# A change to a kernel

A Trainium2 kernel in raw Bass. Each change is traced through the code before it is run; then its result is given, and at the end why.

## The inputs

From the reference program:

~~~python
D_MODEL = 1024
BATCH = 1
SEQ = 1024
DEPTH = 1
MIX_WIDTH = D_MODEL
HG_HEADS = 4
HG_DK = 128
HG_DV = 128
HG_KEY_WIDTH = HG_HEADS * HG_DK
HG_VAL_WIDTH = HG_HEADS * HG_DV
HG_CHUNK = 64
ATT_HEADS = 8
ATT_KV_HEADS = 2
ATT_GROUP = ATT_HEADS // ATT_KV_HEADS
ATT_HD = 64
ATT_Q_WIDTH = ATT_HEADS * ATT_HD
ATT_KV_WIDTH = ATT_KV_HEADS * ATT_HD
WINDOW = 128
ATT_BLOCK = 128
HG_COLS = 2 * HG_KEY_WIDTH + 2 * HG_VAL_WIDTH
ATT_COLS = ATT_Q_WIDTH + 2 * ATT_KV_WIDTH
IN_COLS = HG_COLS + ATT_COLS
D_FF = 2816
CONV_W = 3
EPS = 1e-6
POOL_WINDOWS = (2, 4, 8, 16)
N_POOL_GROUPS = len(POOL_WINDOWS)
POOL_GROUP_DIM = D_MODEL // 8
POOL_W = N_POOL_GROUPS * POOL_GROUP_DIM
FOX_HEADS = 8
FOX_HEAD_DIM = 64
FOX_W = FOX_HEADS * FOX_HEAD_DIM
Q_BLOCK = 128
OFF_POOL = 0
OFF_Q = OFF_POOL + POOL_W
OFF_K = OFF_Q + FOX_W
OFF_V = OFF_K + FOX_W
OFF_F = OFF_V + FOX_W
OFF_GP = OFF_F + FOX_HEADS
OFF_GF = OFF_GP + D_MODEL
IN_W = OFF_GF + D_MODEL
N_MEM = 256
X_HEADS = 4
def setup_inputs(seed=0):
    out = dict(first_inputs(seed))
    for name, value in second_inputs(seed + 1).items():
        if name != "x":
            out[name + "_2"] = value
    return out
def setup_inputs(seed=0):
    import zlib
    import numpy as np
    out = dict(_drawn_inputs(seed))
    spreads = {}
    factors = {'b_attn': 3.208,
     'hg_norm_w': 4.715,
     'sinks': 8.0,
     'norm_ffn_w': 3.562,
     'conv_b': 4.933,
     'conv_b_2': 8.0}
    for name, (base, spread) in spreads.items():
        noise = np.random.default_rng([zlib.crc32(name.encode()), seed]).standard_normal(out[name].shape)
        drawn = base * np.exp(spread * noise) if base else spread * noise
        out[name] = __import__('jax').numpy.asarray(drawn.astype(out[name].dtype))
    for name, factor in factors.items():
        out[name] = (out[name] * factor).astype(out[name].dtype)
    return out
~~~

## The kernel

This version passes the check below. Parts that the changes do not touch are left out, as marked.

~~~python
from contextlib import ExitStack
import concourse.bass as bass
from concourse import mybir
F32 = mybir.dt.float32
F32R = mybir.dt.float32r
BF16 = mybir.dt.bfloat16
I32 = mybir.dt.int32
U8 = mybir.dt.uint8
ALU = mybir.AluOpType
ACT = mybir.ActivationFunctionType
AX = mybir.AxisListType
P = 128
# ... lines 13 to 15 left out
HALF = 512
# ... lines 17 to 23 left out
HG = 4
LEVELS = 7
# ... lines 26 to 87 left out
def program(nc, a, out):
# ... lines 89 to 102 left out
    with ExitStack() as ctx:
# ... lines 104 to 131 left out
        lvl = sb("lvl", [P, LEVELS, P], U8)
# ... lines 133 to 154 left out
        zq1 = dram("zq1", (HG * P, T))
        zf1 = dram("zf1", (HG * P, T))
        zg1 = dram("zg1", (HG * P, T))
# ... lines 158 to 582 left out
        class Join(Stage):
# ... lines 584 to 593 left out
            def tile(self, pe, n):
# ... lines 595 to 600 left out
                if n == 0:
                    pe.wait_ge(*first.lo(1))
                    pe.wait_ge(*first.o_lo(HG - 1))
# ... lines 604 to 1241 left out
                load_acts(2)
                load_acts(3)
                if self.second:
                    residual(0, 1)
                    residual(1, 1)
                    residual(1, 0)
                    residual(0, 0)
                load_acts(4)
                load_acts(5)
                load_rows(2)
                store_acts(FG - 1)
                for n in range(3, self.CHUNKS):
                    load_rows(n)
                    if n + 3 < self.CHUNKS:
                        load_acts(n + 3)
                    if not self.second and 4 <= n < 8:
                        residual(n % 2, n // 2 - 2)
                sp.wait_ge(*self.rows_ready(self.CHUNKS))
            def gpsimd(self, pool):
                def units(c):
                    order = self.unit_order(c)
                    def high(j):
                        pool.wait_ge(*self.operand_free(c, j))
                        if j in self.SUMS:
                            pool.wait_ge(*self.w_sum(4 * c + self.SUMS[j]))
                        else:
                            pool.wait_ge(*self.strip_loaded[c % 2](16 * (c // 2) + 16))
                        pool.tensor_copy(self.operand(WH, c, j), self.operand_raw(c, j)).then_inc(self.w_hi.sem, 1)
                    def low(j):
                        pool.wait_ge(*self.w_hi(self.unit(c, j)))
                        if j in (1, 2):
                            pool.wait_ge(*self.w_sum(4 * c + (2 if j == 1 else 4)))
                        pool.tensor_tensor(self.operand(WL, c, j), self.operand_raw(c, j), self.operand(WH, c, j).bitcast(F32), ALU.subtract)\
                            .then_inc(self.w_low.sem, 1)
                    if c == 0:
                        for j in order:
                            low(j)
                        return
                    high(order[0])
                    for i in range(1, 7):
                        high(order[i])
                        low(order[i - 1])
                    low(order[6])
                def rows(n):
                    slot = self.SLOTS[n % 3]
                    pool.wait_ge(*self.rows_loaded[n % 2](16 * (n // 2) + 16))
                    if n == 0:
                        pool.wait_ge(*self.product(2 * self.GROUPS - 2, 4))
                    elif n < 3:
                        pool.wait_ge(*self.product(2 * self.GROUPS - 1, 4 if slot else 3))
                    else:
                        pool.wait_ge(*self.chunk_done(n - 3))
                    for j in range(5):
                        if j < 4:
                            cols = slice(j * HALF, (j + 1) * HALF)
                            pool.tensor_copy(wh[slot][:, cols], raw[n % 2][:, cols]).then_inc(self.rows_hi.sem, 1)
                        if j:
                            cols = slice((j - 1) * HALF, j * HALF)
                            pool.wait_ge(*self.rows_hi(4 * n + j))
                            ins = pool.tensor_tensor(wl[slot][:, cols], raw[n % 2][:, cols], wh[slot][:, cols].bitcast(F32), ALU.subtract)
                    ins.then_inc(self.rows_ready.sem, 1)
                for c in range(2 * self.GROUPS):
                    units(c)
                for n in range(self.CHUNKS):
                    rows(n)
            def held(self):
                return {self.SLOTS[n % 3]: self.chunk_done(n) for n in range(self.CHUNKS - 3, self.CHUNKS)}
        class First(Stage):
            follows = True
            CHUNKS = (("v", 0, "in1_v_mk", 0), ("mk", 0, "in1_v_mk", 1), ("mk", 1, "mem", 0), ("mv", 0, "mem", 1), ("mv", 1, "mem_g", 0),
                      ("g", 0, "mem_g", 1), ("f", 1, "in1_fq2", 0), ("q", 1, "in1_fq2", 1), ("v", 1, "in1_vg2", 0), ("g", 1, "in1_vg2", 1),
                      ("a", 0, "in1_a_kv", 0), ("kv", 0, "in1_a_kv", 1), ("a", 1, "in1_a2", 0))
            AHEAD = 8
            STEPS = 9
            HEADS_AT = (9, 11, 13)
            def __init__(self, name, enter):
                self.enter = enter
                super().__init__(name)
            @staticmethod
            def parts(what):
# ... lines 1322 to 1328 stand in the diff
                self.n = n
                self.h_full, self.h_done = c("project_full", 4), c("project_z_done", 4)
                self.q_full, self.q_done = c("projecttokens_full", n), c("projecttokens_free", n)
                self.zst = [c(f"project_z_stored{j}", 16 * uses) for j, uses in enumerate((2, 2, 11, 10))]
                release("in1_fq", 0, self.h_full, 2, 0)
                release("in1_fq", 1, self.h_full, 4, 0)
                at = 0
                for what, _, seg, pos in self.CHUNKS:
                    at += self.parts(what)
                    release(seg, pos, self.q_full, at, 0)
                self.m_full, self.m_hi, self.m_lo = c("half_acc1", KT), c("half_hi0", KT), c("half_lo0", KT)
                per_head = {"f_loaded": 16, "q_loaded": 16, "v_loaded": 16, "g_loaded": 16, "fk": 2, "scan": 8, "dd": 14, "ex": 7, "mr": 7, "pl": 8, "pr": 8, "e0": 2}
                def s(what):
                    return c("hgrn_" + what, HG * per_head.get(what, 1))
                self.f_loaded, self.q_loaded, self.v_loaded, self.g_loaded = s("f_loaded"), s("q_loaded"), s("v_loaded"), s("g_loaded")
                self.fk, self.lnf, self.scan = s("fk"), s("lnf"), s("scan")
                self.dd, self.ex, self.mr, self.pl, self.pr = s("dd"), s("ex"), s("mr"), s("pl"), s("pr")
                self.e0, self.q0, self.de, self.ke, self.ee = s("e0"), s("q0"), s("de"), s("ke"), s("ee")
                self.tk, self.kc, self.kv, self.st, self.oo = s("tk"), s("kc"), s("kv"), s("st"), s("oo")
                self.vt, self.vc = s("vt"), s("vc")
                self.sq, self.ss, self.l2, self.r2, self.n1, self.n2, self.hi, self.lo = (
                    s(x) for x in ("sq", "ss", "l2", "r2", "n1", "n2", "hi", "lo"))
                self.o_stored, self.o_loaded = s("o_stored"), s("o_loaded")
                def x(j):
                    return XTf[:, j * T:(j + 1) * T]
                self.q, self.v, self.b, self.k, self.KE, self.KET, self.o = (x(j) for j in range(7))
                self.v_odd = self.v.rearrange("p (c a n) -> p c a n", a=2, n=P)[:, :, 1, :]
                self.vt_bank = PS[:, 6, :].rearrange("p (c n) -> p c n", n=P)
                self.E = [x(7), sc(T, T)]
                self.M = [sc(5 * T, T), sc(2 * T, T)]
                self.ST, self.Q0, self.S = sc(0, T), sc(3 * T, T), sc(4 * T, T)
                self.F = self.E[1]
                self.R = self.S
                self.ends = sm[:, 0:NBLK]
                self.g, self.f = aHf[:, 0, :], aHf[:, 1, :]
                self.level = [PS[:, 4, :], PS[:, 5, :]]
                self.w_loaded = [c("attend_loaded0", 64), c("attend_loaded1", 64)]
                self.wV_turned, self.wV_ready, self.o_hi, self.o_lo = c("hgrn_wV_turned", 1), c("hgrn_wV_ready", 1), s("o_hi"), s("o_lo")
                self.s_full, self.m_ready, self.e_done = c("attend_s_full", 16), c("attend_m_ready", 16), c("attend_exp_done", 16)
                self.mx, self.inv, self.p_ready = c("attend_mx", 16), c("attend_inv", 32), c("attend_den", 32)
# ... lines 1369 to 1375 stand in the diff
                self.vz_done = self.q_done(36)
                self.wP = [self.E[1], self.M[1], self.ST]
                self.wPT = [[sc((3 + j) * T + i * HALF, HALF) for i in range(2)] for j in range(2)]
            def lower(self, l):
                return self.M[l % 2][:, 0:HALF]
            def upper(self, l):
                return self.M[l % 2][:, HALF:T]
            def first_tiles(self, pe):
                for h in range(2):
                    for pos in range(2):
                        if h == 0:
                            pe.wait_ge(w_ready[pos], use("in1_fq", pos, 0) + 2)
                        H, L = weights(pos, KT)
                        for k in range(KT):
                            if pos == 0:
                                pe.wait_ge(*self.enter.lo[h](max(k + 1, 4) if h else k + 1))
                            half_tiles(pe, H, L, (0, 1), k, KT, h, (4 * pos + h, 4 * pos + 2 + h), self.h_full if h else None)
                            if h == 0:
                                self.enter.between(pe, pos, k)
            def products(self, pe):
                n = 0
                for what, _, seg, pos in self.CHUNKS:
                    slot = segments[seg][1][pos][0]
                    pe.wait_ge(w_ready[slot], use(seg, pos, 0) + 2)
                    H, L = weights(slot, KT)
                    for part in range(self.parts(what)):
                        pe.wait_ge(*(self.q_done(n - 1) if n >= 2 else self.h_done(1)))
                        bank = PS[:, n % 2, :]
                        tokens, u = (), (UH, UL)
                        if what == "v":
                            tokens = (2 * part, 2 * part + 1)
                        elif what == "mv":
                            tokens, u = (0, 1), UM
                            pe.wait_ge(*self.m_lo(KT))
                        if what == "mk":
                            pe.wait_ge(*self.m_lo(KT))
                            for f in range(2):
                                for k in range(KT):
                                    for j, (w, x) in enumerate(((H, UM[0]), (H, UM[1]), (L, UM[0]))):
                                        mm = pe.matmul(bank[:, f * MEM:(f + 1) * MEM], w[:, k, f * P:(f + 1) * P], x[:, k, :],
                                                       start=(k == 0 and j == 0), stop=(k == KT - 1 and j == 2))
                        elif not tokens:
                            f, h = part // 2, part % 2
                            for k in range(KT):
                                for j, (w, x) in enumerate(((H, UH), (H, UL), (L, UH))):
                                    mm = pe.matmul(bank, w[:, k, f * P:(f + 1) * P], x[:, k, half(h)],
                                                   start=(k == 0 and j == 0), stop=(k == KT - 1 and j == 2))
                        for y, t in enumerate(tokens):
                            out = bank[:, y * CH:(y + 1) * CH]
                            for k in range(KT):
                                for j, (w, x) in enumerate(((H, u[0]), (L, u[0]), (H, u[1]))):
                                    mm = pe.matmul(out, x[:, k, t * P:(t + 1) * P], w[:, k, :],
                                                   start=(k == 0 and j == 0), stop=(k == KT - 1 and j == 2))
                        mm.then_inc(self.q_full.sem, 1)
                        n += 1
                        yield
            def memory_tiles(self, pe):
                pe.wait_ge(*self.enter.by_dve(6))
                for k in range(KT):
                    if k in (0, 2, 4):
                        pe.wait_ge(*self.h_done(k // 2 + 2))
                    if k >= 6:
                        pe.wait_ge(*self.m_lo(k - 5))
                    for b in range(2):
                        tr = pe.transpose(self.memory_tile(k)[:, b * P:(b + 1) * P], MN[:, b, k * P:(k + 1) * P], ident[:])
                    tr.then_inc(self.m_full.sem, 1)
            def memory_tile(self, k):
                return PS[:, 2 + k % 6, 0:MEM]
            def sums(self, pe, h):
                pe.wait_ge(*self.sq(h + 1))
                pe.wait_ge(*self.kc(h + 1))
                if h == HG - 1:
                    pe.wait_ge(*self.wV_ready(1))
                for x in range(2):
                    mm = pe.matmul(pair(1)[:, half(x)], ones[:], self.o[:, half(x)], start=True, stop=True)
                mm.then_inc(self.ss.sem, 1)
            def head_step(self, pe, h, p):
                def c(t, n):
                    return t[:, n * P:(n + 1) * P]
                if p == 0:
                    pe.wait_ge(*self.fk(h * 2 + 2))
                    pe.wait_ge(*self.q_loaded(h * 16 + 16))
                    if h:
                        pe.wait_ge(*self.kc(h))
                    else:
                        pe.wait_ge(*self.m_lo(KT))
                    for n in range(NBLK):
                        mm = pe.matmul(c(pair(1), n), c(self.k, n), c(self.q, n), start=True, stop=True)
                    mm.then_inc(self.pl.sem, 1)
                if 1 <= p <= LEVELS:
                    l = p - 1
                    pe.wait_ge(*self.mr(h * LEVELS + (l + 1)))
                    if l >= 2:
                        pe.wait_ge(*self.pr(h * 8 + l))
                    for i in range(NBLK // 2):
                        mm = pe.matmul(c(self.level[l % 2], i), c(self.lower(l), i), c(self.upper(l), i), start=True, stop=True)
                    mm.then_inc(self.pl.sem, 1)
                if p == 1 and h:
                    pe.wait_ge(*self.pr(h * 8 + 1))
                    self.sums(pe, h - 1)
                if p == 3:
                    pe.wait_ge(*self.ke(h + 1))
                    pe.wait_ge(*(self.l2(h) if h else self.pr(1)))
                    for n in range(NBLK):
                        mm = pe.transpose(c(pair(1), n), c(self.KE, n), ident[:])
                    mm.then_inc(self.tk.sem, 1)
                if p == 4:
                    pe.wait_ge(*self.v_loaded(h * 16 + 16))
                    if h:
                        pe.wait_ge(*self.n1(h))
                    pe.matmul(self.vt_bank, turned_ident, self.v_odd, start=True, stop=True).then_inc(self.vt.sem, 1)
                if p == 6:
                    pe.wait_ge(*self.kc(h + 1))
                    pe.wait_ge(*self.vc(h + 1))
                    for n in range(NBLK):
                        mm = pe.matmul(c(pair(3), n), c(self.KET, n), c(self.v, n), start=True, stop=True)
                    mm.then_inc(self.kv.sem, 1)
                if p == 8:
                    pe.wait_ge(*self.pr(h * 8 + 8))
                    pe.wait_ge(*self.st(h * 7 + 7))
                    pe.wait_ge(*self.q0(h + 1))
                    for n in range(NBLK):
                        mm = pe.matmul(c(pair(3), n), c(self.v, n), c(self.ST, n), start=True, stop=n == 0)
# ... lines 1499 to 1505 stand in the diff
                return (0, 1) if b == 0 else (b - 1, 2)
            def turn_values(self, pe):
                pe.wait_ge(*self.vz_done)
                pe.wait_ge(*self.kc(HG))
                for n in range(NBLK):
                    mm = pe.transpose(pair(1)[:, n * P:(n + 1) * P], self.vz[:, n * P:(n + 1) * P], ident[:])
                mm.then_inc(self.wV_turned.sem, 1)
            def window(self, pe, products):
                def scores(u):
                    g, b = u // 8, u % 8
                    k0, nk = self.window_keys(b)
                    if b == 0:
                        pe.wait_ge(*self.w_loaded[g](64))
                    if u == 0:
                        pe.wait_ge(*self.pr(HG * 8))
                    elif u <= self.SPREAD:
                        pe.wait_ge(*self.mx(u))
                    elif u == self.SPREAD + 1:
                        pe.wait_ge(*self.q_done(self.n))
                    else:
                        pe.wait_ge(*self.mx(u - 1))
                    for i in range(4):
                        r, t = i // 2, i % 2
                        rows = slice(r * 64, (r + 1) * 64)
                        mm = pe.matmul(self.scores_at(u)[:, i * CH:i * CH + nk * P], self.wQ[2 * g + t][rows, b * P:(b + 1) * P],
                                       self.wK[g][rows, k0 * P:(k0 + nk) * P], start=True, stop=True)
                    mm.then_inc(self.s_full.sem, 1)
                def turn(u):
                    k0, nk = self.window_keys(u % 8)
                    pe.wait_ge(*self.p_ready(2 * u + 2))
                    pe.wait_ge(*(self.pt_done(u) if u >= 1 else self.l2(HG)))
                    for j in range(nk):
                        for i in range(4):
                            tr = pe.transpose(PS[:, 2 + j, i * P:(i + 1) * P], self.wP[u % 3][:, i * CH + j * P:i * CH + (j + 1) * P], ident[:])
                    tr.then_inc(self.pt_full.sem, 1)
                def values(u):
                    g, b = u // 8, u % 8
                    k0, nk = self.window_keys(b)
                    pe.wait_ge(*self.pt_done(u + 1))
                    if u == 0:
                        pe.wait_ge(*self.wV_ready(1))
                    pe.wait_ge(*(self.wo_lo(u - 1) if u >= 2 else self.n1(HG)))
                    for r in range(2):
                        for j in range(nk):
                            mm = pe.matmul(PS[r * 64:(r + 1) * 64, 6 + u % 2, 0:CH], self.wV[:, (k0 + j) * P + g * 64:(k0 + j) * P + (g + 1) * 64],
                                           self.wPT[u % 2][j][:, r * CH:(r + 1) * CH], start=j == 0, stop=j == nk - 1)
                    mm.then_inc(self.wo_full.sem, 1)
                for t in range(16 + 3):
                    if t < 16:
                        scores(t)
                    if t == 0:
                        self.sums(pe, HG - 1)
                    if 0 <= t - 2 < 16:
                        turn(t - 2)
                    if 0 <= t - 3 < 16:
                        values(t - 3)
                    if t < self.SPREAD:
                        next(products)
                    if t >= 16:
                        self.then.tile(pe, t - 16)
            def tensor(self, pe):
                self.first_tiles(pe)
                products = self.products(pe)
                for n in range(self.AHEAD):
                    next(products)
                    if n == 1:
                        self.memory_tiles(pe)
                for h in range(HG):
                    for p in range(self.STEPS):
                        self.head_step(pe, h, p)
                        if p in self.beside(h):
                            next(products)
                        if h == HG - 1 and p == 6:
                            self.turn_values(pe)
                self.window(pe, products)
            def scalar(self, act):
                uses, stored = [0] * 4, {}
                battn = PCOL["b_attn"][1]
                def store(j, dst, z, name):
                    act.dma_start(dst, z).then_inc(self.zst[j].sem, 16)
# ... lines 1586 to 1638 left out
                                    store(j, ak1[:, :], z, "k")
                                tile += 1
                            yield
                def load(dst, src, loaded, *names):
                    for name in names:
                        act.wait_ge(*stored[name])
                    act.dma_start(dst, src).then_inc(loaded.sem, 16)
                def load_rows(dst, src, h, loaded, what):
                    load(dst, src[h * P:(h + 1) * P, :], loaded, what + str(h))
                def load_values(h):
                    load(self.v.rearrange("p (c n) -> p c n", c=NBLK), v1.rearrange("(c p) n -> p c n", p=P)[:, :, h * P:(h + 1) * P],
                         self.v_loaded, f"v{h // 2}0", f"v{h // 2}1")
                def logarithm(h):
                    act.wait_ge(*self.fk(h * 2 + 1))
                    act.wait_ge(*(self.mr(h * LEVELS) if h else self.fk(2)))
                    act.activation(self.E[0], self.F if h else self.E[0], ACT.Ln).then_inc(self.lnf.sem, 1)
                evacuated = evacuations()
                for n in range(self.AHEAD):
                    if n == 1:
                        for k in range(KT):
                            act.wait_ge(*self.m_full(k + 1))
                            if k == 0:
                                act.wait_ge(*self.enter.stored[1](32))
                            act.activation(UM[0][:, k, :], self.memory_tile(k), ACT.Copy, scale=pc("mem_g_2", k)).then_inc(self.m_hi.sem, 1)
                    if n == 2:
                        load(self.KE, zf1[0:P, :], self.f_loaded, "f0")
                        load_rows(self.q, zq1, 0, self.q_loaded, "q")
                    if n == 4:
                        logarithm(0)
                    if n == 5:
                        for j in range(2):
                            act.wait_ge(*self.zst[j](uses[j]))
                        load_values(0)
                    next(evacuated)
                for j in range(2, 4):
                    act.wait_ge(*self.zst[j](uses[j]))
                def squares(h):
                    act.wait_ge(*self.oo(h + 1))
                    if h:
                        act.wait_ge(*self.o_stored(16 * h))
                    act.activation(self.o, pair(3), ACT.Square).then_inc(self.sq.sem, 1)
                def log_of_sums(h):
                    act.wait_ge(*self.ss(h + 1))
                    act.activation(self.R, pair(1), ACT.Ln, bias=eps, scale=1.0 / P).then_inc(self.l2.sem, 1)
                def root(h):
                    act.wait_ge(*self.l2(h + 1))
                    act.activation(self.R, self.R, ACT.Exp, scale=-0.5).then_inc(self.r2.sem, 1)
                def head_step(h, p):
                    def decay(l):
                        act.wait_ge(*self.dd(h * 14 + 2 * (l + 1)))
                        act.activation(self.E[l % 2], self.E[l % 2], ACT.Exp).then_inc(self.ex.sem, 1)
                    if p == 0:
                        if h:
                            squares(h - 1)
                            load_values(h)
                        decay(0)
                        act.wait_ge(*self.scan(h * 8 + 8))
                        act.activation(self.ends.rearrange("p (n t) -> p n t", t=1),
                                       self.b.rearrange("p (n t) -> p n t", n=NBLK)[:, :, P - 1:P], ACT.Exp).then_inc(self.e0.sem, 1)
                        act.activation(self.Q0, self.b, ACT.Exp).then_inc(self.e0.sem, 1)
                        act.wait_ge(*self.de(h + 1))
                        act.activation(self.KE, self.KE, ACT.Exp).then_inc(self.ee.sem, 1)
                    if p == 1:
                        decay(1)
                        if h + 1 < HG:
                            act.wait_ge(*self.fk(h * 2 + 2))
                            load_rows(self.f, zf1, h + 1, self.f_loaded, "f")
                    if p == 2:
                        if h:
                            log_of_sums(h - 1)
                            root(h - 1)
                        decay(2)
                    if p == 3:
                        decay(3)
                    if p == 4:
                        act.wait_ge(*self.tk(h + 1))
                        act.activation(self.KET, pair(1), ACT.Copy).then_inc(self.kc.sem, 1)
                        decay(4)
                    if p == 5:
                        if h:
# ... lines 1719 to 1724 stand in the diff
                    if p == 6:
                        decay(6)
                    if p == 7 and h + 1 < HG:
                        act.wait_ge(*self.mr(h * LEVELS + LEVELS))
                        act.wait_ge(*self.q0(h + 1))
                        load_rows(self.q, zq1, h + 1, self.q_loaded, "q")
                    if h == HG - 1:
                        if p == 6:
# ... lines 1733 to 1744 stand in the diff
                    load(self.wQ[t], aq1[t * P:(t + 1) * P, :], self.w_loaded[t // 2], f"a{t}")
                def load_keys(g):
                    for r in range(2):
                        load(self.wK[g][r * 64:(r + 1) * 64, :], ak1[g * 64:(g + 1) * 64, :], self.w_loaded[g], "k")
                for h in range(HG):
                    for p in range(self.STEPS):
                        head_step(h, p)
                        if p == 8 and h + 1 < HG:
                            logarithm(h + 1)
                        if p - 1 in self.beside(h):
                            next(evacuated)
                last = HG - 1
                squares(last)
                def probs(u):
                    nk = self.window_keys(u % 8)[1]
                    act.wait_ge(*self.m_ready(u + 1))
                    nm, den = self.columns(1, u), self.columns(3, u)
                    act.activation(self.columns(2, u), self.columns(2, u), ACT.Exp).then_inc(self.es.sem, 1)
                    for i in range(4):
                        x = self.wP[u % 3][:, i * CH:i * CH + nk * P]
                        e = act.activation(x, x, ACT.Exp, bias=nm[:, i:i + 1], scale=0.125, accum_out=den[:, i:i + 1])
                    e.then_inc(self.e_done.sem, 1)
                def turned(u):
                    n = self.window_keys(u % 8)[1] * HALF
                    act.wait_ge(*self.pt_full(u + 1))
                    if u == 1:
                        act.wait_ge(*self.n1(HG))
                    if u >= 2:
                        act.wait_ge(*self.wo_full(u - 1))
                    act.activation(sc((3 + u % 2) * T, n), pair(1)[:, 0:n], ACT.Copy).then_inc(self.pt_done.sem, 1)
                def high(u):
                    g, b = u // 8, u % 8
                    act.wait_ge(*self.wo_full(u + 1))
                    act.activation(UH[:, 4 + 2 * g:6 + 2 * g, b * P:(b + 1) * P], PS[:, 6 + u % 2, 0:CH].rearrange("p (t n) -> p t n", t=2),
                                   ACT.Copy).then_inc(self.wo_hi.sem, 1)
                for t in range(16 + 4):
                    if 0 <= t - 4 < 16:
                        high(t - 4)
                    if 0 <= t - 2 < 16:
                        turned(t - 2)
                    if t < 16:
                        probs(t)
                    if t in self.HEADS_AT:
                        h = self.HEADS_AT.index(t)
                        act.wait_ge(*self.o_loaded(16))
                        act.activation(UH[:, h, :], ULf[:, h, :], ACT.Copy).then_inc(self.o_hi.sem, 1)
                    if t == 1:
                        root(last)
                    if t == 4:
                        act.wait_ge(*self.n2(HG))
                        act.activation(UH[:, last, :], self.o, ACT.Copy).then_inc(self.hi.sem, 1)
                    if t == 0:
                        log_of_sums(last)
                    if t < self.SPREAD:
                        next(evacuated)
                    if t == self.SPREAD:
                        load_queries(2)
                        load_queries(3)
                        act.wait_ge(*self.o_stored(16 * last))
                        act.dma_start(ULf[:, 0:last, :], o1.rearrange("(k p) t -> p k t", p=P)).then_inc(self.o_loaded.sem, 16)
            def columns(self, what, u):
                return sm[:, what * 8 + (u % 2) * 4:what * 8 + (u % 2) * 4 + 4]
            def vector(self, dve):
                for k in range(KT):
                    dve.wait_ge(*self.m_hi(k + 1))
                    dve.scalar_tensor_tensor(out=UM[1][:, k, :], in0=self.memory_tile(k), scalar=pc("mem_g_2", k), in1=UM[0][:, k, :].bitcast(F32),
                                             op0=ALU.mult, op1=ALU.subtract).then_inc(self.m_lo.sem, 1)
                def halves(t, m):
                    v = t.rearrange("p (n h m) -> p n h m", h=2, m=m)
                    return v[:, :, 0, :], v[:, :, 1, :]
                def evens(t):
                    return t.rearrange("p (n t) -> p n t", n=NBLK)[:, 0::2, :]
                def odds(t):
                    return t.rearrange("p (n t) -> p n t", n=NBLK)[:, 1::2, :]
                def normed(h):
                    dve.wait_ge(*self.r2(h + 1))
                    dve.scalar_tensor_tensor(out=self.o, in0=pair(3), scalar=pc("hg_norm_w"), in1=self.R,
                                             op0=ALU.mult, op1=ALU.mult).then_inc(self.n1.sem, 1)
                def gated(h):
                    dve.wait_ge(*self.n1(h + 1))
                    dve.wait_ge(*self.g_loaded(h * 16 + 16))
                    dve.tensor_tensor(self.o, self.o, self.g, ALU.mult).then_inc(self.n2.sem, 1)
                def head_step(h, p):
                    def exponents(l):
# ... lines 1829 to 1832 left out
                        if l >= 2:
                            dve.wait_ge(*self.mr(h * LEVELS + (l - 1)))
                        dve.tensor_tensor(e0, ref, b0, ALU.subtract).then_inc(self.dd.sem, 1)
                        dve.tensor_tensor(e1, b1, ref, ALU.subtract).then_inc(self.dd.sem, 1)
                    def decayed(l):
# ... lines 1838 to 1842 left out
                        dve.wait_ge(*self.ex(h * LEVELS + (l + 1)))
# ... lines 1844 to 1847 left out
                        dve.tensor_tensor(self.upper(l).rearrange("p (n m) -> p n m", m=m), q1, e1, ALU.mult).then_inc(self.mr.sem, 1)
# ... lines 1849 to 1857 left out
                    if p == 0:
                        dve.wait_ge(*self.f_loaded(h * 16 + 16))
                        if h:
                            dve.wait_ge(*self.mr(h * LEVELS))
# ... lines 1862 to 1889 left out
                    if 1 <= p <= LEVELS:
# ... lines 1891 to 1893 left out
                    if p == 2:
# ... lines 1895 to 1897 left out
                        dve.tensor_tensor(self.Q0, self.q, self.Q0, ALU.mult).then_inc(self.q0.sem, 1)
# ... lines 1899 to 1914 left out
                for h in range(HG):
# ... lines 1916 to 1957 left out
                last = HG - 1
# ... lines 1959 to 2471 left out
        class Chain(Stage):
# ... lines 2473 to 2548 left out
            def scores(self, pe, t):
# ... lines 2550 to 2555 left out
                for b in range(2):
                    q0 = h * HALF + (2 * r + b) * P
                    mm = pe.matmul(self.scores_bank(t)[:, b * MEM:(b + 1) * MEM], self.Q[head][:, q0:q0 + P], self.K[head],
# ... lines 2559 to 2979 left out
        def _(pool):
# ... lines 2981 to 3006 left out
            masks = aLf[:, 1, 0:LEVELS * P]
            pool.memset(masks, 1.0).then_inc(masks_ready, 1)
            pool.wait_ge(masks_ready, 1)
            for last in range(2):
                for l in range(LEVELS):
# ... lines 3012 to 3084 left out
~~~

## The check

Each version is built for the chip and then run in the instruction-level simulator with its race detector on. The run must end, and the outputs must be finite and agree with the reference within bounds. A version can fail by a data race, a semaphore race, a deadlock, NaN or inf, wrong values, a read of memory that it has not written, or a refusal by the build. The simulator fills memory that was never written with NaN and refuses most reads of bytes that still belong to an earlier tile.

## Change 1, to the kernel above

~~~diff
--- before.py
+++ after.py
@@ -1322,7 +1322,7 @@
                 return 1 if what in ("mk", "mv") else 4
             @staticmethod
             def beside(h):
-                return range(8) if h < HG - 1 else (0, 1, 2, 3, 5)
+                return range(8) if h < HG - 1 else (0, 1, 2, 3, 5, 7)
             def setup(self):
                 c = counter
                 n = sum(self.parts(what) for what, _, _, _ in self.CHUNKS)
@@ -1369,7 +1369,7 @@
                 self.pt_full, self.pt_done = c("attend_pt_full", 16), c("attend_pt_copied", 16)
                 self.wo_full, self.wo_hi, self.wo_lo = c("attend_o_full", 16), c("turnheads_hi", 16), c("turnheads_free", 16)
                 self.es = c("join_res1", 16)
-                self.wQ = [self.b, self.k, self.q, self.v]
+                self.wQ = [self.b, self.f, self.q, self.v]
                 self.wK = [self.KE, self.KET]
                 self.wV = self.E[0]
                 self.vz = aLf[:, 1, :]
@@ -1499,7 +1499,7 @@
                         if n:
                             mm = pe.matmul(c(pair(3), n), c(self.S, n), c(self.Q0, n), start=False, stop=True)
                     mm.then_inc(self.oo.sem, 1)
-            SPREAD = 3
+            SPREAD = 2
             def scores_at(self, u):
                 return pair(2) if u <= self.SPREAD else pair(2 * (u % 2))
             def window_keys(self, b):
@@ -1719,6 +1719,9 @@
                             act.wait_ge(*self.n2(h))
                             act.dma_start(o1[(h - 1) * P:h * P, :], self.o).then_inc(self.o_stored.sem, 16)
                         load_rows(self.g, zg1, h, self.g_loaded, "g")
+                        if h == HG - 1:
+                            load_queries(1)
+                            load_keys(0)
                         decay(5)
                         act.wait_ge(*self.vt(h + 1))
                         act.activation(self.v_odd, self.vt_bank, ACT.Copy).then_inc(self.vc.sem, 1)
@@ -1733,12 +1736,8 @@
                             load_queries(0)
                         if p == 7:
                             act.wait_ge(*self.kv(HG))
-                            load_keys(0)
                             load_keys(1)
                         if p == 8:
-                            act.wait_ge(*self.mr(HG * LEVELS))
-                            act.wait_ge(*self.q0(HG))
-                            load_queries(1)
                             act.wait_ge(*self.wV_turned(1))
                             act.activation(self.wV, pair(1), ACT.Copy).then_inc(self.wV_ready.sem, 1)
                 def load_queries(t):
~~~

### Trace

1. The diff, in order.
- `beside(HG - 1)` gains 7. This moves one product on PE and one evacuation on ACT, using banks 0/1 and `q_full`/`q_done`.
- `wQ[1]` moves from `self.k` to `self.f` (`aHf[:, 1, :]`).
- `SPREAD` goes from 3 to 2. It feeds `scores_at`, the wait chain in `scores`, the products on PE, the evacuations on ACT and the late query loads.
- `load_queries(1)` and `load_keys(0)` are added on ACT at head 3, p = 5.
- The old `load_keys(0)` at p = 7 and `load_queries(1)` at p = 8 go, along with the waits `mr(HG * LEVELS)` and `q0(HG)`.

2. Do the product counts still close? The chunks give 9*4 + 4 = 40 parts. PE calls 8 + 3*8 + 6 + 2 = 40. ACT tests `p - 1 in self.beside(h)`. Head 3 then evacuates at p = 1, 2, 3, 4, 6, 8, six times, and the window adds two at t = 0 and 1, again 40. Product 37 on PE at p = 7 waits `q_done(36)`, met by ACT's evacuation after p = 4. Evacuation 37 follows the `wV` copy at p = 8, whose `wV_turned` comes from PE at p = 6, ahead of product 37. No cycle appears.

3. Are the early loads traced after their sources are stored? The `a` chunk 0 is products 28 to 31, evacuated in head 2. The `kv` chunk is 32 to 35, evacuated after p = 1 to 4 of head 3. `load` waits `stored[name]`, so a1 and k are in DRAM at p = 5. Both helper functions are defined before the head loop runs. `w_loaded[0]` receives queries 0 and 1 and two key halves, 4*16 = 64, as `self.w_loaded[g](64)` expects.

4. May `KE` be overwritten at p = 5? Its last printed reader is the PE transpose at p = 3, which increments `tk`. ACT at p = 4 waits `tk(h + 1)`. The matmul at p = 6 reads `KET` and `v`, not `KE`. This load is ordered by that wait.

5. May `f` be overwritten at p = 5? Head 3's `f` is consumed by DVE around `fk`. The ordinary reload waits `fk(h * 2 + 2)`, a wait head 3 skips. ACT has, however, passed `scan(h * 8 + 8)` and `de(h + 1)`, DVE results of the same head, and PE needed `fk(8)` before its `pl`. The DVE lines reading `f` are left out. VectorE is strict FIFO according to the Trainium skill's TensorE page, so the scan results plausibly cover them. Since `self.k` is no longer a load target, the removed `mr`/`q0` waits have no remaining client in `load_queries(1)`. Other window-time users of `aHf[:, 1, :]` are not printed.

6. The late query loads now run at t = 2. `q` and `v` receive a2 and a3, products 36 to 39, the last evacuated at t = 1. `squares(last)` waited `oo(4)`, covering `v`. `probs(0)` follows scores 0, which waited `pr(HG * 8)`, covering the level work on `q`. Those targets are free.

7. Scores, by trips, with `SPREAD` = 2.
- u = 0: pair(2), waits `pr(32)`.
- u = 1: pair(2), waits `mx(1)`.
- u = 2: pair(2), waits `mx(2)`.
- u = 3: `u <= self.SPREAD` is false, so the bank is pair(2 * (3 % 2)) = pair(2). The wait is the `u == self.SPREAD + 1` branch, `q_done(40)`, alone.
- u = 4: pair(0), waits `mx(3)`. Its product-bank hazard is covered by the wait at u = 3.
- u = 5: pair(2), waits `mx(4)`, correct for unit 3.
- u = 15: pair(2), waits `mx(14)`, correct for unit 13.
In the old code the special branch fell on u = 4, whose target pair(0) held product banks, so `q_done(40)` was the fitting wait. Now it falls on an odd u whose target held unit 2's scores.

8. Does something else make PE wait for unit 2's reader before scores(3)? Between scores(2) and scores(3), PE runs only `turn(0)`, which waits `p_ready(2)` and `l2(HG)`, both about unit 0 and the sums. There is no `next(products)` at t = 2. `q_done(40)` answers evacuation 39, which ACT reaches at the end of t = 1, after `probs(1)` with `m_ready(2)`. That is before `probs(2)` and its `m_ready(3)`, so it does not imply `mx(3)`. Nothing printed supplies that edge.

9. Consequence: scores(3) writes banks 4 and 5 while DVE may still be reading unit 2's scores there, or before it starts. The PSUM page says a PE write against a VectorE read on one bank and quadrant is not arbitrated and must be semaphore-guarded. All four 512-column parts use full partitions, so the regions overlap completely.

10. Weighing: the counts, loads and removed waits hold, with a small residue at `f`. The missing `mx(3)` is an unordered write after read on pair(2), reached early in the window and independent of timing for a race detector. Wrong values could follow, but the race should be reported first. Forecast: a data race at scores(3).

Verdict before the run: it fails with a data race (chance of passing: 4 in 100).

### Result

The version failed with a data race.

~~~text
RaceCondition: Single-core race (core 0)
WRITE(XTf_49) without proper synchronization with prior op READ(XTf_49) which is DVE instruction #313, but this WRITE is only synchronized with DVE instructions through #309.
Prior Instruction I-21305 : DVE TensorTensor out=[dt.float32@SC_set+5632:[[6144, 128], [1, 512]]] in=[dt.float32@XTf_49_set+1:[[8192, 128], [2, 512]], dt.float32@XTf_49_set+7169:[[8192, 128], [2, 512]]] op=AluOpType.mult  update:S[hgrn_mr]++1
Current Instruction I-18198 : ACT Activation wait:S[hgrn_wV_turned]>=1 out=[dt.float32@XTf_49_set+7168:[[8192, 128], [1, 1024]]] in=[dt.float32@PS_set+1024:[[4096, 128], [1, 1024]], 0, 1, 0] func=ActivationFunctionType.Copy  update:S[hgrn_wV_ready]++1
~~~

## Trying a fix

DVE instruction #313 reads `XTf` from column 7169 in steps of 2, which is `self.E[0]`; its output at `SC` 5632 is `self.upper(l)` of `self.M[0]`, counted by `hgrn_mr`. ACT's copy to `self.wV`, the same `E[0]`, waits only `hgrn_wV_turned`, covering DVE through #309. At head 3 `decay(6)` hands `E[0]` to DVE, and PE's value transposes need none of that product. The deleted `act.wait_ge(*self.mr(HG * LEVELS))` stood before both `load_queries(1)` and this copy. The copy must get it back; `q0(HG)` concerns no read of `E[0]`. Step 8's fault is the same kind of slip: `scores(3)` needs `mx(3)`, while `q_done(self.n)` belongs to unit 4, the first on `pair(0)`. Both branches must move up by one.

~~~diff
--- before.py
+++ after.py
@@ -1519,7 +1519,7 @@
                     if u == 0:
                         pe.wait_ge(*self.pr(HG * 8))
-                    elif u <= self.SPREAD:
+                    elif u <= self.SPREAD + 1:
                         pe.wait_ge(*self.mx(u))
-                    elif u == self.SPREAD + 1:
+                    elif u == self.SPREAD + 2:
                         pe.wait_ge(*self.q_done(self.n))
                     else:
@@ -1739,4 +1739,5 @@
                             load_keys(1)
                         if p == 8:
+                            act.wait_ge(*self.mr(HG * LEVELS))
                             act.wait_ge(*self.wV_turned(1))
                             act.activation(self.wV, pair(1), ACT.Copy).then_inc(self.wV_ready.sem, 1)
~~~

`mr(28)` closes all level products of head 3 before `wV` is written, and the passing kernel waited for it at this place, after ACT had issued `decay(6)`, so no cycle is expected. Unit 3 now waits `mx(3)`, unit 4 waits `q_done(40)`, and unit 5 keeps `mx(4)`. No count changes. The remaining risk is another user of `aHf[:, 1, :]` in left-out lines, where the early `load_queries(1)` or the window's reads could race. Chance of passing: 73 in 100.

The patched version passed the check.

The run confirms that the race on `E[0]` is gone and that no further fault shows; the patched version was not run on a chip. `mr(28)` cures the reported race. The `scores` hunks were not tested alone, so the run does not prove them, and what `mx` counts rests on left-out DVE lines. The patch gives up running the `wV` copy beside the last level product; both early loads, `beside` and `SPREAD = 2` stay.

## Why change 1 failed

The copy into `wV` is an overwrite, so it must wait for the last reader of the old bytes. PE raises `wV_turned` after its level step at p = 6, which waited for `mr` 27; the last multiply counts 28. Before the change the wait ahead of `load_queries(1)` also guarded the copy behind it. The rule comes from the message and the code. The Trainium skill's overview calls unsynchronised access to one memory a real hazard between independent engines, so a chip could overwrite decay factors before they are read; not run.

The trace in hindsight. The verdict was right, but the race reported was on the `wV` copy, not on scores(3). No step followed the copy into `E[0]`. Step 5 asked only whether the removed waits had a client in `load_queries(1)`, and step 10's "removed waits hold" is false: `mr` 28 was still needed. Step 9's "All four 512-column parts" is false: `nk * P` is 256.

The product count of 40 in step 2 recounts correctly. Steps 7 and 8 rightly find that u = 3 drops `mx(3)` and that no printed line replaces it; no run shows this second fault by itself, and the patched version closes it together with the first. Step 5's closing of `f` rested on left-out DVE lines; the patched version keeps that load and passed.

To carry over. When a wait is deleted along with the load it stood before, list every later read or write that the wait also ordered, on the same engine and on engines that wait for its later signals. Find the buffer behind each alias, and check that some remaining chain of waits still puts each one after the accesses it conflicts with.
